# A change to a kernel

A Trainium2 kernel in raw Bass. Each change is traced through the code before it is run; then its result is given, and at the end why.

## The inputs

From the reference program:

~~~python
D_MODEL = 1024
BATCH = 1
SEQ = 1024
DEPTH = 1
DEC_BATCH = 8
DEC_SEQ = 8
PAST_LEN = 4096
PAGE_SIZE = 128
MIX_W = D_MODEL
POOL_W = MIX_W // 2
POOL_WINDOWS = (2, 4, 8, 16)
N_POOL_GROUPS = len(POOL_WINDOWS)
POOL_GROUP_W = POOL_W // N_POOL_GROUPS
POOL_HIST = max(POOL_WINDOWS) - 1
N_HEADS = 8
V_DIM = (MIX_W - POOL_W) // N_HEADS
NOPE_DIM = 64
ROPE_DIM = 32
Q_LORA = D_MODEL // 4
KV_LORA = D_MODEL // 4
IN_W = POOL_W + Q_LORA + KV_LORA + ROPE_DIM
D_FF = 4 * D_MODEL
N_MOD = 6
ROPE_BASE = 10000.0
EPS = 1e-6
Q_BLOCK = 128
SOFTMAX_SCALE = 1.0 / math.sqrt(NOPE_DIM + ROPE_DIM)
NEG_INF = -1e30
kernel_name = "hymba_pool_mla_adaln_decode_step"
_drawn_inputs = setup_inputs
def setup_inputs(seed: int = 0) -> dict:
    key = jax.random.key(seed)
    ks = jax.random.split(key, 32)
    f32 = jnp.float32
    n_pages = PAST_LEN // PAGE_SIZE
    n_used = DEC_BATCH * n_pages
    n_phys = n_used + n_used // 4
    nrm = lambda k, shape, s: jax.random.normal(k, shape, f32) * s
    page_table = jax.random.permutation(ks[0], n_phys)[:n_used].reshape(DEC_BATCH, n_pages).astype(jnp.int32)
    return {
        "x_prompt": nrm(ks[1], (BATCH, SEQ, D_MODEL), 1.0),
        "x_sample": nrm(ks[2], (DEC_BATCH, DEC_SEQ, D_MODEL), 1.0),
        "cache_latent": nrm(ks[3], (DEPTH, n_phys, PAGE_SIZE, KV_LORA), 1.0),
        "cache_krope": nrm(ks[4], (DEPTH, n_phys, PAGE_SIZE, ROPE_DIM), 1.0),
        "state_pool": nrm(ks[5], (DEPTH, DEC_BATCH, POOL_HIST, POOL_W), 1.0),
        "page_table": page_table,
        "c_prompt": nrm(ks[6], (BATCH, D_MODEL), 1.0),
        "c_sample": nrm(ks[7], (DEC_BATCH, D_MODEL), 1.0),
        "w_mod": nrm(ks[8], (DEPTH, D_MODEL, N_MOD * D_MODEL), 0.5 * D_MODEL ** -0.5),
        "b_mod": nrm(ks[9], (DEPTH, N_MOD * D_MODEL), 0.02),
        "g_mix": 1.0 + nrm(ks[10], (DEPTH, D_MODEL), 0.05),
        "w_in": nrm(ks[11], (DEPTH, D_MODEL, IN_W), D_MODEL ** -0.5),
        "g_q": 1.0 + nrm(ks[12], (DEPTH, Q_LORA), 0.05),
        "w_uq": nrm(ks[13], (DEPTH, Q_LORA, N_HEADS, NOPE_DIM + ROPE_DIM), Q_LORA ** -0.5),
        "g_kv": 1.0 + nrm(ks[14], (DEPTH, KV_LORA), 0.05),
        "w_uk": nrm(ks[15], (DEPTH, KV_LORA, N_HEADS, NOPE_DIM), KV_LORA ** -0.5),
        "w_uv": nrm(ks[16], (DEPTH, KV_LORA, N_HEADS, V_DIM), KV_LORA ** -0.5),
        "w_pool": nrm(ks[17], (DEPTH, N_POOL_GROUPS, POOL_GROUP_W, POOL_GROUP_W), POOL_GROUP_W ** -0.5),
        "pool_scale": 1.0 + nrm(ks[18], (DEPTH, POOL_W), 0.1),
        "w_out": nrm(ks[19], (DEPTH, MIX_W, D_MODEL), MIX_W ** -0.5),
        "g_mlp": 1.0 + nrm(ks[20], (DEPTH, D_MODEL), 0.05),
        "w_up": nrm(ks[21], (DEPTH, D_MODEL, D_FF), D_MODEL ** -0.5),
        "w_down": nrm(ks[22], (DEPTH, D_FF, D_MODEL), D_FF ** -0.5),
        "g_final": 1.0 + nrm(ks[23], (D_MODEL,), 0.05),
    }
def setup_inputs(seed=0):
    import zlib
    import numpy as np
    out = dict(_drawn_inputs(seed))
    spreads = {}
    factors = {'cache_latent': 8.0,
     'cache_krope': 8.0,
     'g_q': 8.0,
     'w_uk': 2.96,
     'pool_scale': 3.03,
     'g_mlp': 2.741}
    for name, (base, spread) in spreads.items():
        noise = np.random.default_rng([zlib.crc32(name.encode()), seed]).standard_normal(out[name].shape)
        drawn = base * np.exp(spread * noise) if base else spread * noise
        out[name] = __import__('jax').numpy.asarray(drawn.astype(out[name].dtype))
    for name, factor in factors.items():
        out[name] = (out[name] * factor).astype(out[name].dtype)
    return out
~~~

## The kernel

This version passes the check below. Parts that the changes do not touch are left out, as marked.

~~~python
from contextlib import ExitStack
import concourse.bass as bass
from concourse import mybir
F32 = mybir.dt.float32
F32R = mybir.dt.float32r
I32 = mybir.dt.int32
U32 = mybir.dt.uint32
ALU = mybir.AluOpType
ACT = mybir.ActivationFunctionType
AX_X = mybir.AxisListType.X
P = 128
D = 1024
KD = D // P
TP = 1024
PT = TP // P
NB, NS = 8, 8
TS = NB * NS
T = TP + TS
TT = PT + 1
H = 8
DN, DR, DV = 64, 32, 64
DQ = DN + DR
C = 256
CC = C // P
# ... lines 25 to 27 left out
HIST = 15
PADL = 16
FF = 4096
FG = 4
PAGES = 32
WT = C + C + DR
EPS = 1e-6
NEG = -1e30
SCALE = 1.0 / (DN + DR) ** 0.5
# ... lines 37 to 39 left out
V_MIX, V_MLP, V_FIN, V_POOL = 48, 56, 64, 72
K_ID, K_MASK, K_NEW, K_COS, K_SIN, K_CNT, K_OFF, K_ALL = 0, 128, 256, 320, 608, 896, 960, 965
PT_BANKS = (0, 1, 3)
# ... lines 43 to 50 stand in the diff
WO_UNITS = 3 * KD
UP_UNITS, DOWN_UNITS = 3 * FG, 3 * KD
GROUPS = FF // (FG * P)
# ... lines 54 to 73 left out
        self.eng, self.sem, self.n = eng, sem, 0
# ... lines 75 to 78 left out
def build(nc, x_p, x_s, cache_lat, cache_kr, state, table, c_p, c_s, w_mod, b_mod, g_mix, w_in, g_q, w_uq,
# ... lines 80 to 84 left out
    def sem(name):
        if name not in sems:
            sems[name] = ctx.enter_context(nc.semaphore(name))
        return sems[name]
# ... lines 89 to 93 left out
    SM = 16512
    X0 = SM + 7936
    H0 = X0 + KD * T * 4
    R0 = H0 + 2 * KD * T * 4
    END = 229368
    def at(name, shape, dt, offset):
        n = 4
        for s in shape[1:]:
            n *= s
        assert offset + n <= END, (name, offset + n - END)
        return nc.alloc_sbuf_tensor_at(name, list(shape), dt, offset=offset)
# ... lines 105 to 113 left out
    ident = sm("ident", [P, P])
# ... lines 115 to 126 left out
    idx = sm("idx", [P, NB, 5], U32)
# ... lines 128 to 138 left out
    krn = at("krn", [P, TS], F32, gate_at + 1472)
    ident2 = at("ident2", [P, 64], F32, gate_at + 1792)
# ... lines 141 to 202 left out
    prob = at("prob", [P, 2, TP], F32, X0)
    vhl = at("vhl", [P, 2, PT, 2 * DV], F32R, X0 + 8192)
    wmod2 = at("wmod2", [P, KD, 512], F32, X0 + 16384)
    wuk_raw = at("wuk_raw", [P, CC, DN], F32, R0 + 98304)
    wuk_hi = at("wuk_hi", [P, CC, DN], F32R, R0 + 98816)
    wuk_lo = at("wuk_lo", [P, CC, DN], F32R, R0 + 99328)
    mx = at("mx", [P, 2], F32, X0 + 34304)
    nmx = at("nmx", [P, 2], F32, X0 + 34336)
    den = at("den", [P, 2], F32, X0 + 34368)
    rden = at("rden", [P, 2], F32, X0 + 34400)
    qs = at("qs", [TS, H * DQ], F32, R0 + 73728)
# ... lines 214 to 241 stand in the diff
    wo_mid = at("wo_mid", [P, 4, 2, KD * P], F32R, R0 + 32768)
    wr = at("wr", [P, 3, 2, KD * P], F32R, R0 + 67584)
    wraw = at("wraw", [P, 2, KD * P], F32, R0 + 92160)
# ... lines 245 to 253 left out
    def bank(i):
        return psa[:, 512 * i:512 * i + 512]
# ... lines 256 to 270 left out
    def norm_act(act, x_ready, between):
# ... lines 272 to 276 left out
        for b, (c0, N) in blocks():
# ... lines 278 to 285 left out
        for b, (c0, N) in blocks():
            n = PL if b == 2 else N
            for c in range(KD):
                act.wait_ge(sem("n_t"), 8 * b + c + 1)
                act.activation(hhi[:, c, c0:c0 + n], sqb[:, b % 2, c, :n], ACT.Identity,
                               bias=modT[:, M_SH1 + c, 0:1]).then_inc(sem("n_hi"), 1)
# ... lines 292 to 294 left out
        for b, (c0, N) in blocks():
# ... lines 296 to 306 left out
        for b, (c0, N) in blocks():
# ... lines 308 to 312 left out
        for b, (c0, N) in blocks():
# ... lines 314 to 316 left out
        for b, (c0, N) in blocks():
# ... lines 318 to 333 left out
    def mod_matmuls(pe, w, out, chunks=range(KD)):
        for c in chunks:
            rows = slice(32 * (c % 2), 32 * (c % 2) + 9)
# ... lines 337 to 345 left out
    def _(sp):
# ... lines 347 to 364 left out
                sp.wait_ge(sem("split"), j - 1)
# ... lines 366 to 415 left out
        for b in range(NB):
            sp.dma_start(pool_s[b, HIST - NS:HIST, :], hist_s[b * NS:b * NS + NS, :]).then_inc(sem("stored"), 16)
# ... lines 418 to 434 left out
        sp.dma_start(qs[:, :], q_scr[PT, 0:TS, :]).then_inc(sem("s4_in"), 16)
# ... lines 436 to 454 left out
        load_wo(1)
        for b in range(NB):
# ... lines 457 to 463 stand in the diff
            load_wo(n)
        for i in range(GROUPS):
# ... lines 466 to 479 left out
    def _(g):
        chain = Chain(g, sem("pool_chain"))
        def split(hi, lo, src):
            chain(g.tensor_scalar(hi, src, 1.0, 0.0, ALU.mult, ALU.add))
            return g.tensor_tensor(lo, src, hi.bitcast(F32), ALU.subtract)
# ... lines 485 to 489 left out
        def split_raw(j):
# ... lines 491 to 502 left out
            split(hi, lo, src).then_inc(sem("split"), 1)
# ... lines 504 to 510 left out
        split(wq_hi[:, :, :], wq_lo[:, :, :], wq_raw[:, :, :]).then_inc(sem("wq_split"), 1)
# ... lines 512 to 514 left out
        g.wait_ge(sem("split"), 10)
# ... lines 516 to 530 left out
        g.tensor_tensor(pc_s[:, :, HIST:], pc_s[:, :, HIST:], src_s[:, :, HIST:], ALU.subtract).then_inc(sem("split"), 1)
        g.sem_inc(sem("wuk_split"), 1)
        def split_wuk(hh):
# ... lines 534 to 536 left out
            split(wuk_hi[:, :, :], wuk_lo[:, :, :], wuk_raw[:, :, :]).then_inc(sem("wuk_split"), 1)
        def split_v(hh, slot, q):
# ... lines 539 to 543 left out
            g.tensor_tensor(lo, src, hi.bitcast(F32), ALU.subtract).then_inc(sem("v_split"), 1)
# ... lines 545 to 548 left out
        def heads(i, last):
            for u in range(2):
                hh = 2 * i + u
                more = not (last and u)
                for t in range(PT):
                    n = (t + 1) * P
                    g.wait_ge(sem("rden"), 8 * hh + t + 1)
                    g.tensor_scalar(prob[:, t % 2, :n], prob[:, t % 2, :n], rden[:, t % 2:t % 2 + 1], 1.0,
                                    ALU.mult, ALU.mult).then_inc(sem("p_ready"), 1)
# ... lines 558 to 566 left out
        barrier(g, 3)
        lat_rows = cache_lat.rearrange("n (q r) c -> (n q) (r c)", r=8)
# ... lines 569 to 596 stand in the diff
            split(hi, lo, raw_in(n)).then_inc(sem("w_split"), 1)
        def split_up(i, f):
            if FG * i + f == 0:
                g.wait_ge(sem("at_mm"), 1)
            elif FG * i + f < 3:
# ... lines 602 to 605 left out
            split(hi, lo, raw_in(up_job(i, f))).then_inc(sem("w_split"), 1)
        def split_down(i, c):
            g.wait_ge(sem("unit_mm"), wo_unit_at(2, KD - 1) + 1 if i == 0 else down_unit_at(i - 1, 2, KD - 1) + 1)
            split(wd_hi[:, c, :], wd_lo[:, c, :], raw_in(down_job(i, c))).then_inc(sem("w_split"), 1)
# ... lines 610 to 633 stand in the diff
            for f in range(FG):
                split_up(i, f)
# ... lines 636 to 638 left out
    def _(pe):
        pe.wait_ge(sem("cst_ready"), 1)
        pe.wait_ge(sem("vec_in"), 16 * 5)
        pe.transpose(bank(6)[:, 0:NV], vrow[:, :], ident[0:NV, 0:NV])
# ... lines 643 to 692 left out
                    pe.wait_ge(sem("split"), c // 2 + 1)
# ... lines 694 to 698 left out
        U_BANKS = ((4, 5, 6), (7, 0, 1))
        for m in range(NG):
            pe.wait_ge(sem("split"), 5 + m)
# ... lines 702 to 753 left out
                pe.wait_ge(sem("split"), 10)
# ... lines 755 to 764 left out
        pe.wait_ge(sem("split"), 9)
# ... lines 766 to 800 left out
        def scores(hh, t):
            pe.wait_ge(sem("exp"), 8 * hh + t + 1)
            n = (t + 1) * P
            at0 = 2048 + 1024 * (t % 2)
# ... lines 805 to 880 left out
        for h in range(H):
            mm = pe.transpose(bank(4)[0:DQ, h * TS:h * TS + TS], qs[:, h * DQ:h * DQ + DQ], ident[0:TS, 0:TS])
        mm.then_inc(sem("qsT_mm"), 1)
        pe.transpose(bank(7)[0:64, 0:NS], mask_new[:, :], ident[0:NS, 0:NS]).then_inc(sem("mask_mm"), 1)
        pe.wait_ge(sem("wukT_ev"), 4)
        pe.wait_ge(sem("qsT_ev"), 1)
        for c in range(CC):
            for h in range(H):
                mm = pe.matmul(bank(5 + c)[:, h * TS:h * TS + TS], wukT[:, h, c * P:c * P + P],
                               qsT[0:DN, h * TS:h * TS + TS], start=True, stop=True)
# ... lines 891 to 983 stand in the diff
            return bank(u % BANKS)
        def wo_unit(p, n):
            u = wo_unit_at(p, n)
# ... lines 987 to 993 stand in the diff
                pe.wait_ge(sem("w_split"), n + 1)
            wh, wl = wo(n)
# ... lines 996 to 1041 left out
        def turn_half(p, j, half, out):
            t = TILES_OF[p][j]
            n = tile_rows(t)
            pe.wait_ge(sem("x_scaled"), KD * p + 4 * half + 4)
# ... lines 1046 to 1061 stand in the diff
        pe.wait_ge(sem("wuv_in"), 16)
        pe.wait_ge(sem("oT_ev"), NB)
        for h in range(H):
            rows = slice((h % 2) * DV, (h % 2) * DV + DV)
            at0 = 4 * TS + h // 2 * TS
            for c in range(CC):
                mm = pe.matmul(bank(7)[rows, at0:at0 + TS], wuv_all[:, c, h * DV:h * DV + DV],
                               oT[:, c, h, :, :].rearrange("p b s -> p (b s)"), start=(c == 0), stop=(c == CC - 1))
# ... lines 1070 to 1077 left out
        for i in range(GROUPS):
# ... lines 1079 to 1082 left out
            for p in range(3):
                for n in range(KD):
# ... lines 1085 to 1089 left out
                    if last and p >= 1 and n >= 2:
                        j, half = (n - 2) // 2, n % 2
# ... lines 1092 to 1106 left out
    def _(act):
        chain = Chain(act, sem("act_chain"))
        act.wait_ge(sem("c_copied"), 1)
        act.activation(cE[:, :, :], cT[:, :, :], ACT.Exp, scale=-1.0).then_inc(sem("c_exp"), 1)
# ... lines 1111 to 1137 left out
        for t in range(TT):
            n = tile_rows(t)
            act.wait_ge(sem("tok_mm"), t + 1)
            for half in range(2):
                chain(act.activation(junk[:n, :], bank(2 * (t % 2) + half)[:n, 0:C], ACT.Square,
                                     accum_out=ssq[:n, t, half:half + 1]))
            act.activation(rsq[:n, t, :], ssq[:n, t, :], ACT.Sqrt, bias=eps[:n, :], scale=1.0 / C)\
               .then_inc(sem("tok_root"), 1)
        U_BANKS = ((4, 5, 6), (7, 0, 1))
        for m in range(NG):
            act.wait_ge(sem("u_mm"), 3 * (m + 1))
            for b, (c0, N) in blocks():
                n = PL if b == 2 else N
                ev = act.activation(ue_p[:, m, PADL + c0:PADL + c0 + n], bank(U_BANKS[m % 2][b])[:, 0:n], ACT.Copy)
# ... lines 1152 to 1154 left out
            ev = act.activation(ue_s[:, m, :, HIST:],
# ... lines 1156 to 1168 left out
                act.wait_ge(sem("split"), 11)
# ... lines 1170 to 1193 left out
        act.wait_ge(sem("split"), 10)
        act.activation(hist_p[:, :], bank(4)[0:HIST, :], ACT.Copy).then_inc(sem("hist_new"), 1)
        pool_in_hi(3)
        for g in range(NG):
# ... lines 1198 to 1202 left out
            for b, (c0, N) in blocks():
                act.activation(cat[:, g, c0:c0 + N], bank(U_BANKS[g % 2][b])[:, 0:N], ACT.Copy,
                               scale=vecT[:, V_POOL + g:V_POOL + g + 1]).then_inc(sem("pool_ev"), 1)
# ... lines 1206 to 1228 left out
        def out_lo(hh, w):
            act.wait_ge(sem("pv_mm"), 2 * hh + w + 5)
            act.wait_ge(sem("o_sum"), 2 * hh + w + 1)
            act.activation(o_lo[:, w, :], bank(2 + w)[DV:P, :], ACT.Copy).then_inc(sem("o_lo_done"), 1)
        def exponentials(hh, t):
            n = (t + 1) * P
            act.wait_ge(sem("neg"), 8 * hh + t + 1)
            act.activation(prob[:, t % 2, 0:n], psa[:, 2048 + 1024 * (t % 2):2048 + 1024 * (t % 2) + n],
                           ACT.Exp, bias=nmx[:, t % 2:t % 2 + 1], scale=SCALE,
                           accum_out=den[:, t % 2:t % 2 + 1]).then_inc(sem("exp"), 1)
        def heads(i, last):
            for u in range(2):
                hh = 2 * i + u
                group = 0
                for t in range(PT):
# ... lines 1244 to 1247 left out
                    if t == 4:
                        act.wait_ge(sem("mod_mm"), hh + 5)
                        act.activation(modrow[0:9, 0, :], bank(2)[0:9, :], ACT.Copy)
                        act.activation(modrow[32:41, 0, :], bank(2)[32:41, :], ACT.Copy).then_inc(sem("mod_row"), 1)
# ... lines 1252 to 1269 left out
        for k in range(4):
            act.wait_ge(sem("wukT_mm"), k + 1)
# ... lines 1272 to 1337 stand in the diff
                act.activation(hhi[:, c, c0:c0 + N], cat[:, c, c0:c0 + N], ACT.Copy).then_inc(sem("cat_hi"), 1)
        cat_high(0)
# ... lines 1340 to 1344 left out
        chain(act.activation(cat[:, 4:8, TP:T], bank(7)[:, 4 * TS:8 * TS].rearrange("p (k n) -> p k n", k=4), ACT.Copy))
# ... lines 1346 to 1351 left out
        def root(p):
# ... lines 1353 to 1356 left out
            act.activation(rr1[:, :N], bank(7)[:, :N], ACT.Sqrt, bias=eps[:, :], scale=1.0 / D).then_inc(sem("n_root"), 1)
        def norm_high(p):
            c0, N = BLOCKS[ORDER[p]]
            base = 25 + (0, 8, 17)[p]
            if ORDER[p] == 2:
                act.wait_ge(sem("n_t"), base + 1)
                act.activation(hhi[:, :, TP:T], cat[:, :, TP:T], ACT.Copy).then_inc(sem("n_hi"), 1)
# ... lines 1364 to 1419 left out
    def _(v):
        chain = Chain(v, sem("dve_chain"))
        tt = v.tensor_tensor
# ... lines 1423 to 1442 left out
        def modulate(n0, src):
            rows = slice(n0, n0 + 4)
# ... lines 1445 to 1545 left out
        v.wait_ge(sem("split"), 10)
# ... lines 1547 to 1568 left out
        def turned_lo(hh, t, group):
            for j0 in range(0, t + 1, 4):
# ... lines 1571 to 1573 left out
                tt(ptb_lo[:, j0:j0 + nb, cols],
                   bank(PT_BANKS[group % 3])[:, 0:nb * P].rearrange("p (k n) -> p k n", k=nb),
                   ptb_hi[:, j0:j0 + nb, cols].bitcast(F32), ALU.subtract).then_inc(sem("pt_lo"), 1)
                group += 1
            return group
        def one_over_sum(hh, t):
            v.wait_ge(sem("exp"), 8 * hh + t + 3)
            v.reciprocal(rden[:, t % 2:t % 2 + 1], den[:, t % 2:t % 2 + 1]).then_inc(sem("rden"), 1)
# ... lines 1582 to 1585 left out
        def maximum(hh, t):
# ... lines 1587 to 1590 left out
            v.tensor_scalar(nmx[:, s], mx[:, s], -SCALE, 0.0, ALU.mult, ALU.add).then_inc(sem("neg"), 1)
        def heads(i, last):
            for u in range(2):
# ... lines 1594 to 1614 left out
                tt(modT[:, bass.ds(16 + 4 * hh, 4), 0:9], bank(2)[:, 0:36].rearrange("p (m n) -> p m n", m=4),
                   vecT[:, bass.ds(16 + 4 * hh, 4)].unsqueeze(2).to_broadcast([P, 4, 9]), ALU.add)\
# ... lines 1617 to 1623 left out
            heads(i, False)
        heads(H // 2 - 1, True)
# ... lines 1626 to 1683 stand in the diff
                v.wait_ge(sem("oT_mm"), b)
            v.tensor_scalar(o_b[:, :], bank(6)[:, 0:C], srd[:, :], 1.0, ALU.mult, ALU.mult).then_inc(sem("o_b"), 1)
        def keep_out(b):
            v.wait_ge(sem("oT_mm"), b + 1)
            for c in range(CC):
# ... lines 1689 to 1707 stand in the diff
            v.wait_ge(sem("cat_hi"), KD * p + c + 1)
            tt(hlo[:, c, c0:c0 + N], cat[:, c, c0:c0 + N], hhi[:, c, c0:c0 + N].bitcast(F32), ALU.subtract)\
                .then_inc(sem("cat_lo"), 1)
        def residual(u, p, n, m):
# ... lines 1712 to 1716 left out
            elif u >= BANKS:
                v.wait_ge(sem("unit_ev"), u - BANKS + 1)
            if ORDER[p] == 2:
                new = xT[:, n, TP:T].rearrange("p (b s) -> p b s", b=NB)
# ... lines 1721 to 1724 left out
            v.scalar_tensor_tensor(out=xT[:, n, c0:c0 + N], in0=out[:, 0:N], scalar=modT[:, n + m, 0:1],
                                   in1=xT[:, n, c0:c0 + N], op0=ALU.mult, op1=ALU.add).then_inc(sem("unit_ev"), 1)
        def add_squares(p):
# ... lines 1728 to 1732 left out
            tt(s[:, 0, :], s[:, 0, :], s[:, 1, :], ALU.add).then_inc(sem("n_sum"), 1)
        def norm_low(p):
# ... lines 1735 to 1738 left out
            if ORDER[p] == 2:
                sample_scale(v, chain, cat[:, :, TP:T], xT[:, :, TP:T], rr1[:, PL:PL + TS], A2, M_SH2).then_inc(sem("n_t"), 1)
                N, base = PL, base + 1
            def scale_x(c):
                v.scalar_tensor_tensor(out=cat[:, c, c0:c0 + N], in0=xT[:, c, c0:c0 + N], scalar=A2[:, c, 0:1],
                                       in1=rr1[:, :N], op0=ALU.mult, op1=ALU.mult).then_inc(sem("n_t"), 1)
            scale_x(0)
            if ORDER[p] == 2:
                v.wait_ge(sem("n_hi"), base)
                tt(hlo[:, :, TP:T], cat[:, :, TP:T], hhi[:, :, TP:T].bitcast(F32), ALU.subtract)
            for c in range(KD):
                if c + 1 < KD:
                    scale_x(c + 1)
                v.wait_ge(sem("n_hi"), base + c + 1)
                v.scalar_tensor_tensor(out=hlo[:, c, c0:c0 + N], in0=cat[:, c, c0:c0 + N], scalar=modT[:, M_SH2 + c, 0:1],
# ... lines 1754 to 1763 stand in the diff
        for c in range(KD):
            cat_low(1, c)
# ... lines 1766 to 1776 left out
        def relu_low(i, k, f, p):
# ... lines 1778 to 1781 left out
            tt(out, out, g_relu[:, f, c0:c0 + N], ALU.mult).then_inc(sem("g_sq"), 1)
            v.wait_ge(sem("g_sq"), UP_UNITS * i + k + 1)
            v.wait_ge(sem("g_hi"), UP_UNITS * i + k + 1)
            tt(g_lo[:, f, c0:c0 + N], out, g_hi[:, f, c0:c0 + N].bitcast(F32), ALU.subtract).then_inc(sem("unit_ev"), 1)
# ... lines 1786 to 1790 left out
        def tile_inverse(p):
            v.wait_ge(sem("n_root"), 6 + p + 1)
            if p == 1:
                v.reciprocal(rr2[:, 6:10], rr2[:, 6:10])
                v.reciprocal(rr2[0:TS, 10:12], rr2[0:TS, 10:12]).then_inc(sem("n_inv"), 1)
            else:
                v.reciprocal(rr2[:, 6 * p:6 * p + 6], rr2[:, 6 * p:6 * p + 6]).then_inc(sem("n_inv"), 1)
# ... lines 1798 to 1874 left out
~~~

## The check

Each version is built for the chip and then run in the instruction-level simulator with its race detector on. The run must end, and the outputs must be finite and agree with the reference within bounds. A version can fail by a data race, a semaphore race, a deadlock, NaN or inf, wrong values, a read of memory that it has not written, or a refusal by the build. The simulator fills memory that was never written with NaN and refuses most reads of bytes that still belong to an earlier tile.

## Change 1, to the kernel above

~~~diff
--- before.py
+++ after.py
@@ -43,8 +43,8 @@
 KEYS = PAGES * P
 BLK = 512
 TILES = BLK // P
-NBLK = KEYS // BLK
-EXP_COLS = ((0, 1024), (1024, 2048), (2048, 3072), (3072, KEYS + NS))
+NPAIR = KEYS // (2 * BLK)
+HALF = KEYS // 2
 M_SH1, M_SC1, M_G1, M_SH2, M_SC2, M_G2 = (KD * j for j in range(6))
 ORDER = (0, 2, 1)
 BANKS = 7
@@ -214,28 +214,23 @@
     wuk_all = at("wuk_all", [P, CC, H * DN], F32, R0 + 76800)
     wukT = at("wukT", [DN, H, C], F32, R0 + 80896)
     qsT = at("qsT", [DQ, H * TS], F32, R0 + 89088)
-    q_hl = at("q_hl", [P, CC, NB, 2 * 64], F32R, X0)
-    qr_hl = at("qr_hl", [P, NB, 2 * 64], F32R, X0 + 8192)
-    s_sb = at("s_sb", [P, KEYS + NS], F32, X0 + 12288)
-    oT = at("oT", [P, CC, H, NB, NS], F32, X0 + 28704)
-    latn = at("latn", [P, CC, TS], F32, X0 + 32800)
-    o_b = at("o_b", [P, C], F32, X0 + 33312)
-    mx5 = at("mx5", [P, NBLK + 1], F32, X0 + 34336)
-    nmx5 = at("nmx5", [P, 1], F32, X0 + 34400)
-    den5 = at("den5", [P, len(EXP_COLS)], F32, X0 + 34432)
-    stat5 = at("stat5", [P, 2], F32, X0 + 34464)
-    sum5, srd = stat5[0:64, 0:1], stat5[:, 1:2]
-    kt_hi = at("kt_hi", [P, 2, CC, BLK], F32R, H0)
-    kt_lo = at("kt_lo", [P, 2, CC, BLK], F32R, H0 + 8192)
-    kr_t = at("kr_t", [P, 2, BLK], F32R, H0 + 16384)
-    s_lo = at("s_lo", [64, 2, BLK], F32, H0 + 16384)
-    pT = at("pT", [P, 2, 8 * 64], F32, R0 + 71680)
-    kr_hl = at("kr_hl", [P, PAGES, 2 * DR], F32R, H0 + 24576)
+    q_f = at("q_f", [P, CC, NB, 64], F32, X0)
+    qr4 = at("qr4", [P, TILES, NB, 64], F32, X0 + 4096)
+    s_sb = at("s_sb", [P, 2, HALF + NS], F32, X0 + 12288)
+    oT = at("oT", [P, CC, H, NB, NS], F32, X0 + 28736)
+    latn = at("latn", [P, CC, TS], F32, X0 + 32832)
+    o_b = at("o_b", [P, C], F32, X0 + 33344)
+    mx5 = at("mx5", [P, 2 * NPAIR + 1], F32, X0 + 34368)
+    den5 = at("den5", [P, 2 * NPAIR + 1], F32, X0 + 34432)
+    stat5 = at("stat5", [P, 4], F32, X0 + 34496)
+    max5, nmx5, sum5, srd = (stat5[:, k:k + 1] for k in range(4))
     pTn = at("pTn", [NS, 64], F32, X0 + 34528)
-    sn_lo = at("sn_lo", [64, NS], F32, X0 + 34784)
-    mask_q = at("mask_q", [P, NS], F32, X0 + 34496)
+    mask_q = at("mask_q", [64, NS], F32, X0 + 34784)
+    kt = at("kt", [P, 2, 2, CC, BLK], F32, H0)
+    kr_t = at("kr_t", [P, 2, 2, P], F32, H0 + 16384)
+    pT = at("pT", [P, 2, TILES, 2, 64], F32, R0 + 71680)
     page = at("page", [P, 2, PAGES, C], F32, R0)
-    pkr = at("pkr", [P, PAGES, DR], F32, R0 + 65536)
+    pkr = (at("pkr0", [P, PAGES, DR], F32, R0 + 65536), at("pkr1", [P, PAGES, DR], F32, H0 + 18432))
     lat_new = at("lat_new", [NS, 2, C], F32, R0 + 69632)
     wuv_all = at("wuv_all", [P, CC, H * DV], F32, R0 + 65536)
     wo_low = at("wo_low", [P, 2, 2, KD * P], F32R, R0)
@@ -457,7 +452,7 @@
             if b >= 2:
                 sp.wait_ge(sem("pv_new"), b - 1)
             if b == NB - 1:
-                sp.wait_ge(sem("kr_split"), 4 * NB)
+                sp.wait_ge(sem("t_mm"), 5 * (NPAIR * (NB - 1) - 1) + 3)
                 sp.dma_start(wuv_all[:, :, :], w_uv.rearrange("(k p) n -> p k n", p=P)).then_inc(sem("wuv_in"), 16)
             sp.dma_start(lat_new[:, b % 2, :], lat_s[b * NS:b * NS + NS, :]).then_inc(sem(f"new_in{b % 2}"), 16)
         for n in range(2, KD):
@@ -569,28 +564,21 @@
         kr_rows = cache_kr.rearrange("n (q r) c -> (n q) (r c)", r=32)
         def gather(b, j):
             if b >= 2:
-                g.wait_ge(sem("pv5"), 8 * (b - 2) + 2 * j + 2)
-                g.wait_ge(sem("t_mm"), 3 * (NBLK * (b - 2) + 2 * j + 2))
+                g.wait_ge(sem("pv5"), NPAIR * (b - 2) + j + 1)
             u = b % 2
             g.indirect_dma_start(page[:, 1 - u, 8 * j:8 * j + 8, :].rearrange("p r c -> p (r c)"), None, lat_rows,
                                  bass.IndirectOffsetOnAxis(idx[:, b, j:j + 1], 0)).then_inc(sem(f"page_in{u}{j}"), 16)
         def gather_rope(b):
-            if b >= 1:
-                g.wait_ge(sem("kr_split"), 4 * b)
-            g.indirect_dma_start(pkr[:, :, :].rearrange("p r c -> p (r c)"), None, kr_rows,
-                                 bass.IndirectOffsetOnAxis(idx[:, b, 4:5], 0)).then_inc(sem("pkr_in"), 16)
-        def split_rope(b, j):
-            g.wait_ge(sem("pkr_in"), 16 * (b + 1))
-            if b >= 1:
-                g.wait_ge(sem("t_mm"), 3 * (NBLK * (b - 1) + 2 * j + 2))
-            rows = slice(8 * j, 8 * j + 8)
-            split(kr_hl[:, rows, 0:DR], kr_hl[:, rows, DR:], pkr[:, rows, :]).then_inc(sem("kr_split"), 1)
+            if b >= 2:
+                g.wait_ge(sem("t_mm"), 5 * (NPAIR * (b - 1) - 1) + 3)
+            g.indirect_dma_start(pkr[b % 2][:, :, :].rearrange("p r c -> p (r c)"), None, kr_rows,
+                                 bass.IndirectOffsetOnAxis(idx[:, b, 4:5], 0)).then_inc(sem(f"pkr_in{b % 2}"), 16)
         def raw_in(q):
             g.wait_ge(sem(f"w_in{q % 2}"), 16 * (q // 2 + 1))
             return wraw[:, q % 2, :]
         def split_wo(n):
             if n >= 2:
-                g.wait_ge(sem("pv5"), 8 * (NB - 1))
+                g.wait_ge(sem("pv5"), NPAIR * (NB - 1))
             if n >= 6:
                 g.wait_ge(sem("pv_new"), NB)
             hi, lo = wo(n)
@@ -610,24 +598,16 @@
         gather_rope(0)
         for j in range(4):
             gather(0, j)
+        gather_rope(1)
         barrier(g, 4)
         for j in range(4):
-            split_rope(0, j)
-        gather_rope(1)
-        for j in range(3):
             gather(1, j)
         split_wo(0)
         split_wo(1)
-        for b in range(NB):
+        for b in range(2, NB):
+            gather_rope(b)
             for j in range(4):
-                if j == 0 and 1 <= b:
-                    gather(b, 3)
-                elif j >= 1 and 1 <= b < NB - 1:
-                    gather(b + 1, j - 1)
-                if b + 1 < NB:
-                    split_rope(b + 1, j)
-            if b + 2 < NB:
-                gather_rope(b + 2)
+                gather(b, j)
         for n in range(2, KD):
             split_wo(n)
         for i in range(GROUPS):
@@ -891,93 +871,110 @@
             mm.then_inc(sem("ql_mm"), 1)
         barrier(pe, 4)
         def turn_keys(n):
-            b, k = n // NBLK, n % NBLK
-            u = b % 2
-            if k % 2 == 0:
-                pe.wait_ge(sem(f"page_in{u}{k // 2}"), 16 * (b // 2 + 1))
+            b, k = n // NPAIR, n % NPAIR
+            pe.wait_ge(sem(f"page_in{b % 2}{k}"), 16 * (b // 2 + 1))
+            def keys(i):
+                G = 4 * n + i
+                if G >= 3:
+                    before = G - 3
+                    if before % 2:
+                        pe.wait_ge(sem("kt_v"), 3 * (before // 4) + before % 4)
+                    else:
+                        pe.wait_ge(sem("kt_a"), before // 2 + 1)
+                for j in range(TILES):
+                    mm = pe.transpose(bank(G % 3)[:, j * P:j * P + P],
+                                      page[:, 1 - b % 2, 8 * k + 4 * (i // 2) + j, i % 2 * P:i % 2 * P + P], ident[:, :])
+                mm.then_inc(sem("t_mm"), 1)
+            keys(0)
+            keys(1)
+            if k == 0:
+                pe.wait_ge(sem(f"pkr_in{b % 2}"), 16 * (b // 2 + 1))
+            if n >= 1:
+                pe.wait_ge(sem("kt_v"), 3 * n - 1)
+            for h in range(2):
+                t0 = 8 * k + 4 * h
+                mm = pe.transpose(bank(3)[:, h * P:h * P + P], pkr[b % 2][:, t0:t0 + TILES, :].rearrange("p t r -> p (t r)"),
+                                  ident[:, :])
+            mm.then_inc(sem("t_mm"), 1)
+            keys(2)
+            keys(3)
+        def key_scores(n):
+            b, u = n // NPAIR, n % 2
+            pe.wait_ge(sem("kt_a"), 2 * n + 2)
+            pe.wait_ge(sem("kt_v"), 3 * n + 3)
+            if n >= 1:
+                pe.wait_ge(sem("s_ev"), n)
             for c in range(CC):
-                if n >= 1:
-                    pe.wait_ge(sem("t_lo"), 2 * (n - 1) + c + 1)
-                for j in range(TILES):
-                    mm = pe.transpose(bank(c)[:, j * P:j * P + P], page[:, 1 - u, TILES * k + j, c * P:c * P + P], ident[:, :])
-                mm.then_inc(sem("t_mm"), 1)
-            pe.wait_ge(sem("kr_split"), 4 * b + k // 2 + 1)
-            if n >= 1:
-                pe.wait_ge(sem("kr_ev"), n)
+                for h in range(2):
+                    pe.matmul(bank(4)[64 * h:64 * h + 64, :], q_f[:, c, b, :], kt[:, u, h, c, :], start=(c == 0), stop=False)
             for j in range(TILES):
-                mm = pe.transpose(bank(2)[0:2 * DR, j * P:j * P + P], kr_hl[:, TILES * k + j, :].bitcast(F32), ident[:, :])
-            mm.then_inc(sem("t_mm"), 1)
-        def key_scores(n):
-            b, u = n // NBLK, n % 2
-            pe.wait_ge(sem("t_lo"), 2 * n + 2)
-            pe.wait_ge(sem("kr_ev"), n + 1)
-            if n >= 2:
-                pe.wait_ge(sem("s_add"), n - 1)
-            out = bank(3 + u)
-            pe.matmul(out, q_hl[:, 0, b, :], kt_hi[:, u, 0, :], start=True, stop=False)
-            for c in range(CC):
-                pe.matmul(out[0:64, :], q_hl[:, c, b, 0:64], kt_lo[:, u, c, :], start=False, stop=False)
-            pe.matmul(out, q_hl[:, 1, b, :], kt_hi[:, u, 1, :], start=False, stop=False)
-            mm = pe.matmul(out, qr_hl[64:128, b, :], kr_t[64:128, u, :], start=False, stop=True)
+                for h in range(2):
+                    mm = pe.matmul(bank(4)[64 * h:64 * h + 64, j * P:j * P + P], qr4[:, j, b, :], kr_t[:, u, h, :],
+                                   start=False, stop=(j == TILES - 1))
             mm.then_inc(sem("s5_mm"), 1)
         def new_scores(b):
             if b >= 2:
-                pe.wait_ge(sem("oT_ev"), b - 1)
-            if b >= 1:
-                pe.wait_ge(sem("pn_ev"), b)
+                pe.wait_ge(sem("pn_ev"), b - 1)
             new = slice(b * NS, b * NS + NS)
             for c in range(CC):
-                pe.matmul(bank(7)[:, 0:NS], q_hl[:, c, b, :].bitcast(F32), latn[:, c, new], start=(c == 0), stop=False)
-            pe.matmul(bank(7)[:, 0:NS], qr_hl[64:96, b, :].bitcast(F32), krn[64:96, new], start=False, stop=True)\
+                pe.matmul(bank(7)[0:64, 0:NS], q_f[:, c, b, :], latn[:, c, new], start=(c == 0), stop=False)
+            pe.matmul(bank(7)[0:64, 0:NS], qr4[64:96, 2, b, :], krn[64:96, new], start=False, stop=True)\
               .then_inc(sem("sn_mm"), 1)
         def turn_probs(b, j):
-            half = slice(64 * (b % 2), 64 * (b % 2) + 64)
-            pe.wait_ge(sem("exp5"), 4 * b + j + 1)
-            if 4 * b + j >= 1:
-                pe.wait_ge(sem("p5_ev"), 4 * b + j)
-            for t in range(8):
-                mm = pe.transpose(bank(5)[:, 64 * t:64 * t + 64], s_sb[half, (8 * j + t) * P:(8 * j + t) * P + P], ident[half, half])
+            pe.wait_ge(sem("exp5"), 5 * b + j + 1)
+            if NPAIR * b + j >= 1:
+                pe.wait_ge(sem("p5_ev"), NPAIR * b + j)
+            for t in range(TILES):
+                at0 = BLK * j + P * t
+                mm = pe.transpose(bank(5)[:, P * t:P * t + P], s_sb[:, b % 2, at0:at0 + P], ident[:, :])
             mm.then_inc(sem("p5_mm"), 1)
-            if j == 3:
-                pe.wait_ge(sem("s_max"), b + 1)
-                pe.transpose(bank(7)[0:NS, 64:128], s_sb[half, KEYS:], ident[half, half]).then_inc(sem("pn_mm"), 1)
-        def times_latents(b, i):
-            if i == 0 and b >= 1:
+            if j == NPAIR - 1:
+                pe.wait_ge(sem("exp5"), 5 * b + 5)
+                pe.wait_ge(sem("sn_ev"), min(b + 2, NB))
+                if b >= 1:
+                    pe.wait_ge(sem("oT_ev"), b)
+                pe.transpose(bank(7)[0:NS, 64:128], s_sb[0:64, b % 2, HALF:], ident[0:64, 0:64]).then_inc(sem("pn_mm"), 1)
+        def times_latents(b, j):
+            if j == 0 and b >= 1:
                 pe.wait_ge(sem("o_b"), b)
-            if i % 2 == 0:
-                pe.wait_ge(sem("p5_ev"), 4 * b + i // 2 + 1)
-            for t in range(4 * i, 4 * i + 4):
-                rows = slice(64 * (t % 2), 64 * (t % 2) + 64)
-                mm = pe.matmul(bank(6)[rows, 0:C], pT[:, i // 2 % 2, 64 * (t % 8):64 * (t % 8) + 64],
-                               page[:, 1 - b % 2, t, :], start=(t < 2), stop=(t == PAGES - 1))
+            pe.wait_ge(sem("p5_ev"), NPAIR * b + j + 1)
+            for t in range(TILES):
+                for h in range(2):
+                    mm = pe.matmul(bank(6)[64 * h:64 * h + 64, 0:C], pT[:, j % 2, t, h, :], page[:, 1 - b % 2, 8 * j + 4 * h + t, :],
+                                   start=(j == 0 and t == 0), stop=(h == 1 and j == NPAIR - 1 and t == TILES - 1))
             mm.then_inc(sem("pv5"), 1)
-            if i == 7:
+            if j == NPAIR - 1:
                 pe.wait_ge(sem("pn_ev"), b + 1)
                 pe.wait_ge(sem(f"new_in{b % 2}"), 16 * (b // 2 + 1))
                 pe.matmul(bank(6)[0:64, 0:C], pTn[:, :], lat_new[:, b % 2, :], start=False, stop=True).then_inc(sem("pv_new"), 1)
         def turn_out(b):
             pe.wait_ge(sem("o_b"), b + 1)
-            pe.wait_ge(sem("pn_ev"), min(b + 2, NB))
+            pe.wait_ge(sem("sn_ev"), min(b + 3, NB))
+            if b == NB - 1:
+                pe.wait_ge(sem("pn_ev"), NB)
+                pe.wait_ge(sem("oT_ev"), NB - 1)
+            elif b >= 1:
+                pe.wait_ge(sem("pn_ev"), b + 1)
             for c in range(CC):
                 mm = pe.matmul(bank(7)[:, P + 64 * c:P + 64 * c + 64], o_b[:, c * P:c * P + P], ident2[:, :],
                                start=True, stop=True)
             mm.then_inc(sem("oT_mm"), 1)
         turn_keys(0)
-        for n in range(NBLK * NB):
-            b, k = n // NBLK, n % NBLK
-            if n + 1 < NBLK * NB:
+        for n in range(NPAIR * NB):
+            b, k = n // NPAIR, n % NPAIR
+            if n + 1 < NPAIR * NB:
                 turn_keys(n + 1)
+            if b >= 1:
+                turn_probs(b - 1, k)
+            if b >= 2 and k == 2:
+                turn_out(b - 2)
             key_scores(n)
-            if b >= 1 and 1 <= k <= 4:
-                turn_probs(b - 1, k - 1)
-            if b >= 2 and k < 2:
-                times_latents(b - 2, 6 + k)
-            if b >= 1 and k >= 2:
-                times_latents(b - 1, k - 2)
-            if b >= 2 and k == 5:
-                turn_out(b - 2)
-            if k == NBLK - 1:
+            if k == 0:
                 new_scores(b)
+                if b >= 2:
+                    times_latents(b - 2, NPAIR - 1)
+            elif b >= 1:
+                times_latents(b - 1, k - 1)
         def unit_bank(u):
             if u >= BANKS:
                 pe.wait_ge(sem("unit_ev"), u - BANKS + 1)
@@ -987,7 +984,9 @@
             c0, N = BLOCKS[ORDER[p]]
             out = unit_bank(u)
             if u == 3:
-                pe.wait_ge(sem("s_add"), NBLK * NB)
+                pe.wait_ge(sem("kt_v"), 3 * NPAIR * NB)
+            if u == 4:
+                pe.wait_ge(sem("s_ev"), NPAIR * NB)
             if u == 6:
                 pe.wait_ge(sem("o_b"), NB)
             if p == 0:
@@ -1046,16 +1045,14 @@
             for c in range(4):
                 mm = pe.transpose(out[:n, c * P:c * P + P], cat[:, 4 * half + c, t * P:t * P + n], ident[:, :])
             mm.then_inc(sem("tile_turned"), 1)
-        times_latents(NB - 2, 6)
-        times_latents(NB - 2, 7)
+        times_latents(NB - 2, NPAIR - 1)
         turn_probs(NB - 1, 0)
-        for j in range(4):
-            if j < 3:
+        for j in range(NPAIR):
+            if j == 2:
+                turn_out(NB - 2)
+            if j < NPAIR - 1:
                 turn_probs(NB - 1, j + 1)
-            times_latents(NB - 1, 2 * j)
-            if j == 3:
-                turn_out(NB - 2)
-            times_latents(NB - 1, 2 * j + 1)
+            times_latents(NB - 1, j)
         wo_unit(0, 0)
         turn_out(NB - 1)
         wo_unit(0, 1)
@@ -1272,66 +1269,58 @@
             act.activation(wukT[:, 2 * k:2 * k + 2, :], bank(k)[0:DN, :].rearrange("p (h c) -> p h c", h=2), ACT.Copy)\
                .then_inc(sem("wukT_ev"), 1)
         act.wait_ge(sem("qsT_ev"), 1)
-        for r0 in (64, 96):
-            ev = act.activation(qr_hl[r0:r0 + DR, :, 0:64].rearrange("p b (h s) -> p b h s", h=H),
-                                qsT[DN:DQ, :].rearrange("p (h b s) -> p b h s", h=H, b=NB), ACT.Copy)
-        ev.then_inc(sem("qr_hi"), 1)
-        for c in range(CC):
-            act.wait_ge(sem("ql_mm"), c + 1)
-            act.activation(q_hl[:, c, :, 0:64].rearrange("p b (h s) -> p b h s", h=H),
-                           bank(5 + c).rearrange("p (h b s) -> p b h s", h=H, b=NB), ACT.Copy).then_inc(sem("ql_hi"), 1)
+        act.wait_ge(sem("qr_clear"), 1)
+        for j in (0, 1):
+            act.activation(qr4[32 * j:32 * j + DR, j, :, :].rearrange("p b (h s) -> p b h s", h=H),
+                           qsT[DN:DQ, :].rearrange("p (h b s) -> p b h s", h=H, b=NB), ACT.Copy)
+        act.wait_ge(sem("ql_mm"), 1)
+        act.activation(q_f[:, 0, :, :].rearrange("p b (h s) -> p b h s", h=H),
+                       bank(5).rearrange("p (h b s) -> p b h s", h=H, b=NB), ACT.Copy)
         barrier(act, 4)
-        def turned_hi5(n):
-            for c in range(CC):
-                act.wait_ge(sem("t_mm"), 3 * n + c + 1)
-                if n >= 2:
-                    act.wait_ge(sem("s5_mm"), n - 1)
-                act.activation(kt_hi[:, n % 2, c, :], bank(c), ACT.Copy).then_inc(sem("t_hi"), 1)
-        def scores_lo(n):
-            act.wait_ge(sem("s5_mm"), n + 1)
+        def keys_turned(n, h):
+            act.wait_ge(sem("t_mm"), 5 * n + 3 * h + 1)
             if n >= 2:
-                act.wait_ge(sem("s_add"), n - 1)
-            act.activation(s_lo[:, n % 2, :], bank(3 + n % 2)[64:128, :], ACT.Copy).then_inc(sem("s5_lo"), 1)
+                act.wait_ge(sem("s5_mm"), n - 1)
+            act.activation(kt[:, n % 2, h, 0, :], bank((4 * n + 2 * h) % 3), ACT.Copy).then_inc(sem("kt_a"), 1)
         def exponentials5(b, j):
-            half = slice(64 * (b % 2), 64 * (b % 2) + 64)
-            c0, c1 = EXP_COLS[j]
             act.wait_ge(sem("s_max"), b + 1)
             if j == 0 and b >= 1:
                 act.wait_ge(sem("sums5"), b)
-            act.activation(s_sb[half, c0:c1], s_sb[half, c0:c1], ACT.Exp, bias=nmx5[half, :],
-                           accum_out=den5[half, j:j + 1]).then_inc(sem("exp5"), 1)
+            rows, c0, c1 = (slice(0, P), BLK * j, BLK * j + BLK) if j < NPAIR else (slice(0, 64), HALF, HALF + NS)
+            act.activation(s_sb[rows, b % 2, c0:c1], s_sb[rows, b % 2, c0:c1], ACT.Exp, bias=nmx5[rows, :], scale=SCALE,
+                           accum_out=den5[rows, j:j + 1]).then_inc(sem("exp5"), 1)
         def probs_turned(b, j):
-            act.wait_ge(sem("p5_mm"), 4 * b + j + 1)
-            if 4 * b + j >= 2:
-                act.wait_ge(sem("pv5"), 2 * (4 * b + j - 2) + 2)
-            act.activation(pT[:, j % 2, :], bank(5), ACT.Copy).then_inc(sem("p5_ev"), 1)
-            if j == 3:
+            g = NPAIR * b + j
+            act.wait_ge(sem("p5_mm"), g + 1)
+            if g >= 2:
+                act.wait_ge(sem("pv5"), g - 1)
+            act.activation(pT[:, j % 2, :, :, :].rearrange("p t h q -> p (t h q)"), bank(5), ACT.Copy).then_inc(sem("p5_ev"), 1)
+            if j == NPAIR - 1:
                 act.wait_ge(sem("pn_mm"), b + 1)
                 if b >= 1:
                     act.wait_ge(sem("pv_new"), b)
                 act.activation(pTn[:, :], bank(7)[0:NS, 64:128], ACT.Copy).then_inc(sem("pn_ev"), 1)
-        def new_lo(b):
-            act.wait_ge(sem("sn_mm"), b + 1)
+        keys_turned(0, 0)
+        keys_turned(0, 1)
+        for n in range(NPAIR * NB):
+            b, k = n // NPAIR, n % NPAIR
+            if n + 1 < NPAIR * NB:
+                keys_turned(n + 1, 0)
             if b >= 1:
-                act.wait_ge(sem("s_max"), b)
-            act.activation(sn_lo[:, :], bank(7)[64:128, 0:NS], ACT.Copy).then_inc(sem("sn_lo_done"), 1)
-        turned_hi5(0)
-        for n in range(NBLK * NB):
-            b, k = n // NBLK, n % NBLK
-            if n + 1 < NBLK * NB:
-                turned_hi5(n + 1)
-            scores_lo(n)
-            if b >= 1 and k < 4:
                 exponentials5(b - 1, k)
-            if b >= 1 and 1 <= k <= 4:
-                probs_turned(b - 1, k - 1)
-            if k == NBLK - 1:
-                new_lo(b)
-        for j in range(4):
+                if k == NPAIR - 1:
+                    exponentials5(b - 1, NPAIR)
+            if n + 1 < NPAIR * NB:
+                keys_turned(n + 1, 1)
+            if b >= 1:
+                probs_turned(b - 1, k)
+        for j in range(NPAIR):
             exponentials5(NB - 1, j)
+            if j == NPAIR - 1:
+                exponentials5(NB - 1, NPAIR)
             if j >= 1:
                 probs_turned(NB - 1, j - 1)
-        probs_turned(NB - 1, 3)
+        probs_turned(NB - 1, NPAIR - 1)
         def cat_high(p):
             c0, N = BLOCKS[ORDER[p]]
             for c in range(KD):
@@ -1626,58 +1615,64 @@
         barrier(v, 3)
         v.wait_ge(sem("qsT_mm"), 1)
         v.tensor_copy(qsT[:, :], bank(4)[0:DQ, :]).then_inc(sem("qsT_ev"), 1)
+        v.memset(qr4[:, :, :, :], 0.0).then_inc(sem("qr_clear"), 1)
         tt(latn[:, :, :], latT_hi[:, :, TP:T].bitcast(F32), latT_lo[:, :, TP:T].bitcast(F32), ALU.add)
-        v.memset(qr_hl[96:128, :, 64:128].bitcast(F32), 0.0)
+        tt(ident2[:, :], ident[:, 0:64], ident[:, 64:128], ALU.add)
         v.wait_ge(sem("mask_mm"), 1)
-        tt(ident2[:, :], ident[:, 0:64], ident[:, 64:128], ALU.add)
-        for r0 in (0, 64):
-            v.tensor_copy(mask_q[r0:r0 + 64, :], bank(7)[0:64, 0:NS])
-        v.wait_ge(sem("qr_hi"), 1)
-        tt(qr_hl[64:96, :, 64:128].rearrange("p b (h s) -> p b h s", h=H),
-           qsT[DN:DQ, :].rearrange("p (h b s) -> p b h s", h=H, b=NB),
-           qr_hl[64:96, :, 0:64].bitcast(F32).rearrange("p b (h s) -> p b h s", h=H), ALU.subtract)
-        for c in range(CC):
-            v.wait_ge(sem("ql_hi"), c + 1)
-            tt(q_hl[:, c, :, 64:128].rearrange("p b (h s) -> p b h s", h=H),
-               bank(5 + c).rearrange("p (h b s) -> p b h s", h=H, b=NB),
-               q_hl[:, c, :, 0:64].bitcast(F32).rearrange("p b (h s) -> p b h s", h=H), ALU.subtract)
+        v.tensor_copy(mask_q[:, :], bank(7)[0:64, 0:NS])
+        v.wait_ge(sem("qsT_ev"), 1)
+        v.wait_ge(sem("qr_clear"), 1)
+        for j in (2, 3):
+            v.tensor_copy(qr4[32 * j:32 * j + DR, j, :, :].rearrange("p b (h s) -> p b h s", h=H),
+                          qsT[DN:DQ, :].rearrange("p (h b s) -> p b h s", h=H, b=NB))
+        v.wait_ge(sem("ql_mm"), 2)
+        v.tensor_copy(q_f[:, 1, :, :].rearrange("p b (h s) -> p b h s", h=H),
+                      bank(6).rearrange("p (h b s) -> p b h s", h=H, b=NB))
         barrier(v, 4)
-        def turned_lo5(n):
-            for c in range(CC):
-                v.wait_ge(sem("t_hi"), 2 * n + c + 1)
-                tt(kt_lo[:, n % 2, c, :], bank(c), kt_hi[:, n % 2, c, :].bitcast(F32), ALU.subtract).then_inc(sem("t_lo"), 1)
-            v.wait_ge(sem("t_mm"), 3 * n + 3)
+        def keys_turned(n):
+            def keys(h):
+                v.wait_ge(sem("t_mm"), 5 * n + 3 * h + 2)
+                v.tensor_copy(kt[:, n % 2, h, 1, :], bank((4 * n + 2 * h + 1) % 3)).then_inc(sem("kt_v"), 1)
             if n >= 2:
                 v.wait_ge(sem("s5_mm"), n - 1)
-            v.tensor_copy(kr_t[64:128, n % 2, :], bank(2)[0:2 * DR, :]).then_inc(sem("kr_ev"), 1)
-        def scores_add(n):
-            b, k = n // NBLK, n % NBLK
-            half = slice(64 * (b % 2), 64 * (b % 2) + 64)
-            v.wait_ge(sem("s5_lo"), n + 1)
-            if b >= 2 and k == 0:
+            keys(0)
+            v.wait_ge(sem("t_mm"), 5 * n + 3)
+            v.tensor_copy(kr_t[:, n % 2, :, :].rearrange("p h k -> p (h k)"), bank(3)[:, 0:2 * P]).then_inc(sem("kt_v"), 1)
+            keys(1)
+        def scores_out(n):
+            b, k = n // NPAIR, n % NPAIR
+            v.wait_ge(sem("s5_mm"), n + 1)
+            if b >= 2:
+                v.wait_ge(sem("p5_mm"), NPAIR * (b - 2) + k + 1)
+            if b >= 1 and k == 0:
+                v.wait_ge(sem("s_max"), b)
+            v.tensor_scalar(s_sb[:, b % 2, BLK * k:BLK * k + BLK], bank(4), 1.0, None, ALU.mult, ALU.max,
+                            accum_out=mx5[:, k:k + 1]).then_inc(sem("s_ev"), 1)
+        def new_out(b):
+            new = s_sb[0:64, b % 2, HALF:]
+            v.wait_ge(sem("sn_mm"), b + 1)
+            if b >= 2:
                 v.wait_ge(sem("pn_mm"), b - 1)
-            v.tensor_tensor_reduce(s_sb[half, BLK * k:BLK * k + BLK], bank(3 + n % 2)[0:64, :], s_lo[:, n % 2, :],
-                                   SCALE, NEG, ALU.add, ALU.max, mx5[half, k:k + 1]).then_inc(sem("s_add"), 1)
+            tt(new, bank(7)[0:64, 0:NS], mask_q[:, :], ALU.add).then_inc(sem("sn_ev"), 1)
+            v.wait_ge(sem("sn_ev"), b + 1)
+            chain(v.reduce_max(mx5[0:64, NPAIR:NPAIR + 1], new, axis=AX_X))
         def maximum5(b):
-            half = slice(64 * (b % 2), 64 * (b % 2) + 64)
-            new = s_sb[half, KEYS:]
-            v.wait_ge(sem("sn_lo_done"), b + 1)
-            chain(tt(new, bank(7)[0:64, 0:NS], sn_lo[:, :], ALU.add))
-            chain(v.scalar_tensor_tensor(out=new, in0=new, scalar=SCALE, in1=mask_q[half, :], op0=ALU.mult, op1=ALU.add))
-            v.wait_ge(sem("s_add"), NBLK * (b + 1))
-            chain(v.reduce_max(mx5[half, NBLK:], new, axis=AX_X))
+            v.wait_ge(sem("s_ev"), NPAIR * (b + 1))
+            chain(v.tensor_copy(mx5[0:64, NPAIR + 1:], mx5[64:128, 0:NPAIR]))
+            chain(v.reduce_max(max5[0:64, :], mx5[0:64, :], axis=AX_X))
             if b >= 1:
-                v.wait_ge(sem("exp5"), 4 * b)
-            v.reduce_max(nmx5[half, :], mx5[half, :], axis=AX_X, negate=True).then_inc(sem("s_max"), 1)
+                v.wait_ge(sem("exp5"), 5 * b)
+            v.tensor_scalar(nmx5[0:64, :], max5[0:64, :], -SCALE, 0.0, ALU.mult, ALU.add)
+            v.tensor_scalar(nmx5[64:128, :], max5[0:64, :], -SCALE, 0.0, ALU.mult, ALU.add).then_inc(sem("s_max"), 1)
         def sums5(b):
-            half = slice(64 * (b % 2), 64 * (b % 2) + 64)
-            v.wait_ge(sem("exp5"), 4 * b + 4)
-            v.reduce_sum(sum5[:, :], den5[half, :], axis=AX_X).then_inc(sem("sums5"), 1)
+            v.wait_ge(sem("exp5"), 5 * b + 5)
+            chain(v.tensor_copy(den5[0:64, NPAIR + 1:], den5[64:128, 0:NPAIR]))
+            v.reduce_sum(sum5[0:64, :], den5[0:64, :], axis=AX_X).then_inc(sem("sums5"), 1)
             v.wait_ge(sem("sums5"), b + 1)
             if b >= 1:
                 v.wait_ge(sem("o_b"), b)
             for r0 in (0, 64):
-                chain(v.reciprocal(srd[r0:r0 + 64, :], sum5[:, :]))
+                chain(v.reciprocal(srd[r0:r0 + 64, :], sum5[0:64, :]))
         def normalise5(b):
             v.wait_ge(sem("pv_new"), b + 1)
             if b >= 1:
@@ -1689,19 +1684,21 @@
                 ev = v.tensor_copy(oT[:, c, :, b:b + 1, :],
                                    bank(7)[:, P + 64 * c:P + 64 * c + 64].rearrange("p (h o s) -> p h o s", h=H, o=1))
             ev.then_inc(sem("oT_ev"), 1)
-        turned_lo5(0)
-        for n in range(NBLK * NB):
-            b, k = n // NBLK, n % NBLK
-            if n + 1 < NBLK * NB:
-                turned_lo5(n + 1)
-            scores_add(n)
+        keys_turned(0)
+        for n in range(NPAIR * NB):
+            b, k = n // NPAIR, n % NPAIR
+            if n + 1 < NPAIR * NB:
+                keys_turned(n + 1)
             if b >= 2 and k == 2:
-                normalise5(b - 2)
-            if b >= 2 and k == 6:
                 keep_out(b - 2)
-            if b >= 1 and k == 4:
+            if b >= 1 and k == NPAIR - 1:
                 sums5(b - 1)
-            if k == NBLK - 1:
+            scores_out(n)
+            if k == 0:
+                new_out(b)
+                if b >= 2:
+                    normalise5(b - 2)
+            if k == NPAIR - 1:
                 maximum5(b)
         def cat_low(p, c):
             c0, N = BLOCKS[ORDER[p]]
@@ -1754,10 +1751,10 @@
                                        in1=hhi[:, c, c0:c0 + N].bitcast(F32), op0=ALU.add, op1=ALU.subtract)\
                  .then_inc(sem("h_ready"), 1)
         normalise5(NB - 2)
+        keep_out(NB - 2)
         sums5(NB - 1)
         for c in range(KD):
             cat_low(0, c)
-        keep_out(NB - 2)
         normalise5(NB - 1)
         keep_out(NB - 1)
         scaled(A2, M_SC2, V_MLP)
~~~

### Trace

1. Hunks in order.
   - Constants: NPAIR = 4096/1024 = 4 and HALF = 2048.
   - Buffers: q_f, qr4, s_sb with two slots, kt, kr_t, pT, a second pkr at H0+18432, and the statistics tiles.
   - SP: the wuv_all wait moves to `t_mm`.
   - Pool: gathers reordered, rope splits removed.
   - PE: turn_keys on banks 0–3, scores in bank 4, probabilities in 5, PV in 6, the rest in 7.
   - wo_unit guards and PE tail rewritten.
   - ACT: qr4/q_f fill, keys_turned, exponentials, probs_turned.
   - DVE: fill, keys_turned, scores_out, new_out, maximum5, sums5, loop; keep_out(NB-2) moves earlier.

2. Space from X0.
   - q_f 4096, qr4 to 12288, s_sb (2·2056·4 = 16448) to 28736, oT to 32832, latn to 33344, o_b to 34368.
   - mx5 ends 34404, den5 34468, stat5 34512, pTn 34784, mask_q 34816. H0 = X0 + 8·1088·4 = X0+34816, so the fit is exact.
   - From H0: kt 16384, kr_t to 18432, pkr1 to 22528. pT ends at R0+75776, over the dead half of `qs`, as the old pT did.

3. Does `gather_rope(1)` before `barrier(g, 4)` overwrite something live at H0+18432? It follows `barrier(g, 3)`. In SBUF, printed work between the barriers uses qs, wuk_all, wukT, qsT, page and pkr0 (all R0), X0 tiles, gate_at tiles, the small tiles ident, mask_new and idx, and latT_hi/latT_lo. The latT addresses and the barrier body are left out, so this residual risk is not decided by printed lines.

4. Fill. The DVE memsets all qr4 and increments `qr_clear`. ACT waits for it before rows 0 and 32; DVE waits before rows 64 and 96. ACT fills q_f chunk 0 after `ql_mm` 1, from bank 5; DVE fills chunk 1 after `ql_mm` 2. Starts 0/32/64/96 with 32 rows are quadrant-aligned. All qr4 bytes are written before use.

5. Key-turn counts. PE gives t_mm 5n+1, +2, +3 (rope), +4, +5. ACT waits 5n+1 and 5n+4, DVE 5n+2, 5n+3, 5n+5: these match i = 0, 2 and i = 1, rope, 3. Is bank G%3 free? `before = G-3`; an odd one waits kt_v 3q+1 or 3q+3, exactly DVE's order; an even one waits kt_a 2q+1 or 2q+2. G=7 (n=1, i=3): before=4, kt_a 3, which is `keys_turned(1, 0)`, ACT's first act of iteration 0. G=127: before=124, kt_a 63, also right. Rope bank 3 waits kt_v 3n-1, the rope copy of n-1.

6. kt and kr_t reuse: both writers wait `s5_mm` n-1 before filling slot n%2, which is key_scores(n-2). key_scores waits kt_a 2n+2, kt_v 3n+3 and `s_ev` n for the single bank 4.

7. Arithmetic. Rope transpose puts row 32t+r on its partition; qr4[:, j] is nonzero only on rows 32j to 32j+31, so four matmuls select tile j. Half h writes rows 64h, different quadrants, so each start flag clears only its own half. The Trainium skill's PSUM page gives that zero region: the bank by the written quadrants. Later partial-column matmuls add onto set bits.

8. Softmax. mx5 columns 0–3 hold both halves, 4 the new keys, 5–8 the copy of rows 64–127; den5 likewise. `maximum5` waits s_ev 4(b+1), chains, then waits exp5 5b before replacing nmx5; s_max rides the second write, and ACT reads both halves after it. Two DVE writes precede one increment; the skill calls the DVE queue strict FIFO. The mask is now added before SCALE: -1e30 becomes about -1e29 and still exponentiates to zero. The accumulator form `None, ALU.mult, ALU.max, accum_out` is taken to reduce by max; its definition is not printed.

9. s_sb reuse: scores_out(b,k) waits p5_mm 4(b-2)+k+1, and new_out waits pn_mm b-1. mx5 column reuse waits s_max b at k=0. den5 reuse waits `sums5` b.

10. Probabilities. The transpose gives bank 5 columns 128t+64h+q, which is pT's (t h q); PV pairs it with page tile 8j+4h+t, the tile scored there. At iteration n, PE turns index n-4 and multiplies n-5; ACT waits pv5 g-1 for slot j%2, met an iteration earlier. Bank 6 restarts after o_b b.

11. Bank 7, shared by three engines. new_scores(b) waits pn_ev b-1; the earlier turn_probs(b-2, 3) already waited sn_ev b and oT_ev b-2. For b=1 no such turn exists: does new_out(0) finish reading? key_scores(4) waits s_ev 4, and DVE held on sn_ev 1 before scores_out(1). The pn transpose in iteration (B+1, 3) waits sn_ev B+2 and oT_ev B. turn_out(b) waits sn_ev b+3; turn_out(0) lacks a pn_ev line, but new_scores(2) waited pn_ev 1.

12. Gathers. Page slot reuse waits pv5 4(b-2)+j+1; PE's in-order matmuls cover the removed t_mm wait. gather(2,0) needs pv5 1, given in iteration (1,1), and is wanted by turn_keys(8) in (1,3). gather(2,3) needs pv5 4, given in (2,0), wanted in (2,2). gather_rope(b) waits 5(4(b-1)-1)+3, the last rope turn of b-2. SP's 138 is n=27, the last pkr0 turn, so wuv_all is safe.

13. Could a loop of waits close? In iteration (b,0), ACT turns keys first, so turn_keys(n+1) finishes, then exponentials run on s_max b from (b-1,3). normalise5(b-2) waits pv_new b-1 from PE's end of that iteration; PE next needs o_b only at (b,1), after s_ev that DVE has already issued. turn_out at (b,2) precedes DVE's keep_out there. No cycle.

14. Tail. times_latents(6,3) frees normalise5(6); turn_out(6) precedes turn_probs(7,3), whose oT_ev 7 comes from the advanced keep_out(6). probs_turned(7,2) needs pv5 29, from times_latents(7,0). turn_out(7) waits o_b 8, pn_ev 8, oT_ev 7. wo_unit banks 0–2 are covered by kt_a 64 and kt_v 96; bank 4 by s_ev 32; bank 5 by p5_ev 32.

15. hhi written by cat_high over the kt area: ACT already waited s_max 8, hence s_ev 32 and all key scores. split_wo waits pv5 28, the end of b=6, and pv_new 8 for n≥6.

16. Weighing. Every traced count and overlay closes. The riskiest printed access is bank 7, closed by the sn_ev/pn_ev/oT_ev waits of turn_probs and turn_out. What remains is the early pkr1 gather and the accumulator form. The forecast is a pass.

Verdict before the run: it passes the check (chance of passing: 80 in 100).

### Result

The version passed the check. It also gave the right result on a Trainium2 chip.

## Why change 1 passed

A near version deadlocked:

~~~text
DeadlockException: Deadlock detected!
simulate(): machine quiescent with 52 timeline(s) still parked — deadlock:
  core 0 I-1061: parked on SemWait { wait: SyncWait { sync_type: semaphore, id: 140, ant_name: Some("pv_new"), wait_mode: sem_ge_imm, wait_value: Some(8), wait_reg: None }, receive_overhead_ns: 8 }
  core 0 I-12985: parked on SemWait { wait: SyncWait { sync_type: semaphore, id: 211, ant_name: Some("pn_mm"), wait_mode: sem_ge_imm, wait_value: Some(8), wait_reg: None }, receive_overhead_ns: 4 }
[cut]
~~~

From that version to this one:

~~~diff
--- before.py
+++ after.py
@@ -1752,8 +1752,8 @@
                  .then_inc(sem("h_ready"), 1)
         normalise5(NB - 2)
+        keep_out(NB - 2)
         sums5(NB - 1)
         for c in range(KD):
             cat_low(0, c)
-        keep_out(NB - 2)
         normalise5(NB - 1)
         keep_out(NB - 1)
~~~

The tightest place is the tail. In `turn_probs(7, 3)` PE now has `pe.wait_ge(sem("oT_ev"), b)`, here 7, before the transpose that increments `pn_mm` to 8. That seventh `oT_ev` comes from `keep_out(NB - 2)` on DVE. This version runs it directly after `normalise5(NB - 2)`; its own wait, `oT_mm` 7, is met by `turn_out(NB - 2)`, which PE issues at j == 2, before `turn_probs(7, 3)`.

The near version put `keep_out(NB - 2)` behind `cat_low(0, c)`. `cat_low` waits for `cat_hi`, which ACT gives only in `cat_high(0)`, after `probs_turned(NB - 1, 3)`. That call waits for `pn_mm` 8, exactly where I-12985 is parked. So DVE waited on ACT, ACT on PE and PE on DVE. I-1061, on `pv_new` 8, is likely `split_wo` on Pool, a follower: `pv_new` 8 needs `pn_ev` 8. The PE and DVE entries are cut from the message.

The original kernel had the late `keep_out` safely: its `turn_probs` waited for `s_max` b + 1 there, not `oT_ev`. The rule, that in-order queues must not wait in a ring, comes from the code and the message.

The trace in hindsight. Step 14 decided it: "whose oT_ev 7 comes from the advanced keep_out(6)" names the line that breaks the ring, though the leg through `cat_low`, `cat_hi` and `pn_mm` 8 is not written out.

Step 2 is false in "the dead half of `qs`": `qs` takes 768·4 = 3072 bytes from R0+73728, and `pT`, ending at R0+75776, covers 2048 of them, two thirds; the overlay still holds.

Step 3 rested on left-out latT addresses and barrier body, and step 8 on a guess about `accum_out`. The simulator pass and the right result on the chip support the reduction by max, and show no harm from the early pkr1 gather for these inputs.

To carry over. When a change adds a cross-engine wait before a signal that a later phase needs, check in the tail that the instruction giving the awaited increment does not stand, on its in-order queue, behind work that itself waits for that later phase.
